# A change to a kernel

A Trainium2 kernel in raw Bass. Each change is traced through the code before it is run; then its result is given, and at the end why.

## The inputs

From the reference program:

~~~python
D_MODEL = 1024
BATCH = 1
SEQ = 1024
DEPTH = 1
DEC_BATCH = 8
DEC_SEQ = 16
PAST_LEN = 512
CHUNK = 64
MIX_W = D_MODEL // 2
N_BRANCH = 4
CONV_W = 4
EPS = 1e-6
S5_GROUP = 16
S5_GROUPS = MIX_W // S5_GROUP
S5_STATE = 64
GDN_HEADS = 4
GDN_DK = MIX_W // GDN_HEADS
GDN_DV = MIX_W // GDN_HEADS
LRU_BLOCKS = 8
LRU_BW = MIX_W // LRU_BLOCKS
LRU_C = 8.0
SSD_HEADS = 8
SSD_HEADDIM = MIX_W // SSD_HEADS
SSD_GROUPS = 2
SSD_STATE = 128
SSD_CONV_DIM = MIX_W + 2 * SSD_GROUPS * SSD_STATE
N_EXPERTS = 16
N_EXPERT_GROUPS = 4
EXPERTS_PER_GROUP = N_EXPERTS // N_EXPERT_GROUPS
TOP_K = 2
D_EXPERT = D_MODEL // 2
MOE_BLOCK = 128
IN_SPLITS = (MIX_W, 3 * MIX_W, MIX_W, GDN_HEADS, GDN_HEADS, MIX_W, MIX_W, MIX_W, SSD_CONV_DIM, SSD_HEADS, N_BRANCH * D_MODEL)
IN_COLS = sum(IN_SPLITS)
kernel_name = 'hybrid_streaming_encoder_step'
~~~

The reference program's inputs, by name, type and shape:

~~~text
x_prompt: float32 [1, 1024, 1024]
x_sample: float32 [8, 16, 1024]
c_prompt: float32 [1, 1024]
c_sample: float32 [8, 1024]
state_s5_re: float32 [1, 8, 32, 64]
state_s5_im: float32 [1, 8, 32, 64]
state_gdn: float32 [1, 8, 4, 128, 128]
cache_gdn_conv: float32 [1, 8, 3, 1536]
state_lru: float32 [1, 8, 512]
cache_lru_conv: float32 [1, 8, 3, 512]
state_ssd: float32 [1, 8, 8, 64, 128]
cache_ssd_conv: float32 [1, 8, 3, 1024]
norm_mix_w: float32 [1, 1024]
norm_moe_w: float32 [1, 1024]
norm_final_w: float32 [1024]
w_ada: float32 [1, 1024, 6144]
b_ada: float32 [1, 6144]
w_in: float32 [1, 1024, 9232]
s5_a_re: float32 [1, 32, 64]
s5_a_im: float32 [1, 32, 64]
s5_b_re: float32 [1, 32, 64, 16]
s5_b_im: float32 [1, 32, 64, 16]
s5_c_re: float32 [1, 32, 16, 64]
s5_c_im: float32 [1, 32, 16, 64]
s5_log_dt: float32 [1, 32]
s5_d: float32 [1, 512]
s5_w_glu: float32 [1, 512, 512]
gdn_conv_w: float32 [1, 4, 1536]
gdn_a_log: float32 [1, 4]
gdn_dt_bias: float32 [1, 4]
gdn_norm_w: float32 [1, 128]
lru_conv_w: float32 [1, 4, 512]
lru_conv_b: float32 [1, 512]
lru_w_a: float32 [1, 8, 64, 64]
lru_b_a: float32 [1, 512]
lru_w_x: float32 [1, 8, 64, 64]
lru_b_x: float32 [1, 512]
lru_lambda: float32 [1, 512]
ssd_conv_w: float32 [1, 4, 1024]
ssd_conv_b: float32 [1, 1024]
ssd_a_log: float32 [1, 8]
ssd_dt_bias: float32 [1, 8]
ssd_d: float32 [1, 8]
ssd_norm_w: float32 [1, 512]
w_branch: float32 [1, 4, 512, 1024]
w_out: float32 [1, 1024, 1024]
router_w: float32 [1024, 16]
router_bias: float32 [16]
moe_w_gate: float32 [1, 16, 1024, 512]
moe_w_up: float32 [1, 16, 1024, 512]
moe_w_down: float32 [1, 16, 512, 1024]
~~~

## The kernel

This version passes the check below. Parts that the changes do not touch are left out, as marked.

~~~python
import itertools
from contextlib import ExitStack
import numpy as np
import concourse.bass as bass
from concourse import mybir
F32 = mybir.dt.float32
ALU = mybir.AluOpType
ACT = mybir.ActivationFunctionType
AX = mybir.AxisListType
P = 128
D = 1024
KD = D // P
NP_TOK, NSEQ, SLEN = 1024, 8, 16
T = NP_TOK + NSEQ * SLEN
N3 = T // 3
NT = T // P
MIX = D // 2
KM = MIX // P
GH, SH = 4, 8
NE = 16
BLK = 32
NGB = ((2 * T + NE * (BLK - 1)) // BLK + 3) // 4
NST = 2 * NGB
NB = 2 * NST
# ... lines 25 to 33 left out
def _cst(name, n):
    CST[name] = (sum(v[1] for v in CST.values()), n)
_cst("ident", P); _cst("ones", P); _cst("eps", 1)
# ... lines 37 to 40 left out
NCST = sum(v[1] for v in CST.values())
VEC = {}
def _vec(name, n):
    VEC[name] = (sum(v[1] for v in VEC.values()), n)
# ... lines 45 to 49 left out
NVEC = sum(v[1] for v in VEC.values())
# ... lines 51 to 53 left out
def plan_tiles():
# ... lines 55 to 62 left out
    count, at = [0, 0], {}
    for name, m, s in names:
        at[(name, m)] = (s, count[s])
        count[s] += 1
    return at
# ... lines 68 to 84 left out
BLOCK_FORMS = [0, 0, 1, 1, 2, 1, 2, 1]
def block_counts():
# ... lines 87 to 92 left out
    for j in range(1, 5):
        n += 1
        count[("sum", 0, j)] = n
    for b, (e, p, h) in enumerate(BLOCKS):
        for j in (1, 2) if b % 2 == 0 else (3, 4):
            if b // 2 + 1 < len(BLOCKS) // 2:
                n += 1
                count[("sum", b // 2 + 1, j)] = n
        if e < 3:
            done = sum(BLOCK_FORMS[:b % 8])
            for i in range(done, done + BLOCK_FORMS[b % 8]):
# ... lines 104 to 117 left out
HALF = {x: (i, sum(j == i for _, j in HALF_LOADS[:n + 1])) for n, (x, i) in enumerate(HALF_LOADS)}
assert len(HALF) == len(HALF_LOADS)
def visits_after():
    after, slots = {}, {}
    for n, (a, p, hs) in enumerate(VISITS):
        slot = HALF[(a, p, hs[0])][0]
        if slot in slots and n > LOOP_UNITS + 2 and a != "gc":
            after.setdefault(UNIT[slots[slot]], []).append(n)
        slots[slot] = (a, p, hs[-1])
# ... lines 127 to 133 left out
ROUTE_MASK, ROUTE_NBLK, ROUTE_POS, ROUTE_E0, ROUTE_OJ, ROUTE_IDS, ROUTE_IDX, ROUTE_TAB, ROUTE_DST = range(1, 10)
# ... lines 135 to 149 left out
STAGE0 = [sum(len(s) for s in STEPS[:c]) for c in range(NT)]
STEP0 = [[sum(sum(s) for s in STEPS[:c]) + sum(STEPS[c][:st]) for st in range(len(STEPS[c]))] for c in range(NT)]
# ... lines 152 to 154 left out
        last = c == NT - 1
# ... lines 156 to 177 left out
        last = c == NT - 1
# ... lines 179 to 201 left out
def build(nc, A):
    with ExitStack() as ctx:
        def sb(name, shape):
            return ctx.enter_context(nc.sbuf_tensor(name, shape, F32))
        def sem(name):
            return ctx.enter_context(nc.semaphore(name))
# ... lines 208 to 211 left out
        cond = sb("cond", [P, 72])
# ... lines 213 to 224 left out
        arena = sb("arena", [P, ARENA])
# ... lines 226 to 230 left out
        AW = [cut(at, 4096) for at in (0, 4096, 17408, 31232)]
# ... lines 232 to 238 left out
        def bank(b, n=512, w=1):
            return psum[:, 512 * b:512 * b + n]
# ... lines 241 to 244 left out
        def c_(name, a=0, n=None):
            o, w = CST[name]
            return cst[:, o + a:o + a + (w if n is None else n)]
        def v_(name, a=0, n=1):
            return vec[:, VEC[name][0] + a:VEC[name][0] + a + n]
        ident, ones = c_("ident"), c_("ones")
# ... lines 251 to 277 left out
        k_act = sem("k_act"); k_dve = sem("k_dve"); l_a = sem("l_a"); l_m = sem("l_m"); l_done = sem("l_done")
        a_wb = sem("a_wb")
        a_wt = sem("a_wt"); a_wc = sem("a_wc"); a_uc = sem("a_uc"); a_v = sem("a_v"); a_ve = sem("a_ve")
        a_ca = sem("a_ca"); a_k = sem("a_k"); a_dd = sem("a_dd"); a_s = sem("a_s"); a_y = sem("a_y")
        a_g = sem("a_g"); a_gs = sem("a_gs"); a_fin = sem("a_fin")
        m_r = sem("m_r"); m_sc = sem("m_sc");
        u_sums = sem("u_sums"); u_fill = sem("u_fill"); u_ev = sem("u_ev"); u_add = sem("u_add")
        u_st = [sem("u_st%d" % i) for i in range(3)]
        y_st = sem("y_st"); y_in = sem("y_in")
# ... lines 287 to 295 stand in the diff
        class Steps:
            def __init__(self, eng, own):
                self.eng, self.own, self.n = eng, own, {}
            def tell(self, ins, s):
                ins.then_inc(s, 1)
                self.n[s.name] = self.n.get(s.name, 0) + 1
            def then(self, ins, s=None):
                s = self.own if s is None else s
# ... lines 304 to 324 left out
        def load_pair(sp, a, i, h=0):
            slot = HALF[(a, i, h)][0]
            sp.dma_start(WH[slot], A[a][i // 2][:, 2048 * (i % 2):2048 * (i % 2 + 1)]).then_inc(s_slot[slot], 16)
# ... lines 328 to 330 left out
        def wait_pair(eng, a, i, h=0):
            slot, n = HALF[(a, i, h)]
            eng.wait_ge(s_slot[slot], 16 * (n + 1))
            return WH[slot]
# ... lines 335 to 360 left out
        fold = cond[:, 0:9]
# ... lines 362 to 389 left out
        STATE = QKV[:, 8:12, 0:NP_TOK].rearrange("p j (b h v) -> p j b h v", b=2, h=GH)
# ... lines 391 to 399 left out
        sCA = [cut(at, CAW).rearrange("p (w q l c) -> p w q l c", w=2, q=4, c=32) for at in (Rs, 17408)]
        sUC = [cut(at, T).rearrange("p (q h n) -> p q h n", q=4, h=2) for at in (Rs + CAW, 17408 + CAW)]
# ... lines 402 to 435 left out
        WSET = 31232
        wset = [cut(0, 12288), cut(WSET, 12288)]
        xg = [cut(12288, D), cut(13312, D)]
        xT = [cut(14336, D), cut(15360, D)]
        esg, ehid, ehT = cut(16384, 256), cut(16896, 256), cut(17408, 256)
# ... lines 441 to 452 left out
        gsig = [cut(at, 2 * NH).rearrange("p (m t) -> p m t", m=2) for at in (28928, 30080, 26624, 27776)]
        gsum = [cut(25472, 2 * NH).rearrange("p (m t) -> p m t", m=2), rows[:, 0:2 * NH].rearrange("p (m t) -> p m t", m=2)]
        bP0, bE1, bE2 = [late_partial[0], s5c[:, 0:NQ4]], late_partial[1], late_partial[2]
        block_forms = [[[cut(at + 576 * (3 * h + j), 576).rearrange("p (k t) -> p k t", k=2) for j in range(3)] for h in range(2)]
                       for at in (31232, 22016, 31232, 12800)]
# ... lines 458 to 461 left out
        YM = {k: cut(at, KM * T).rearrange("p (k t) -> p k t", k=KM) for k, at in Y_AT.items()}
# ... lines 463 to 481 left out
        n_sq, used = GH + NT, GH - 1
        for name, m, terms in (("gdn_ss", 0, 0), ("ssd_ss", 0, KM)):
            root_no[(name, m)] = len(root_no)
            sq_no[(name, m)] = list(range(n_sq, n_sq + terms))
            for i in range(terms):
                if i < terms - 1:
                    used += 1
                    sq_reader[n_sq + i] = (s_sq_used, used)
# ... lines 490 to 493 left out
        def pe_tile(pe, name, m, w, src, K):
# ... lines 495 to 497 left out
            for n in range(3):
                if n == 2:
                    yield
# ... lines 501 to 521 left out
        def ada_cols(b, at, stage):
            for m in range(4):
                last = nc.tensor.matmul(bank(b)[:, at + 9 * m:at + 9 * (m + 1)], stage[:, P * m:P * (m + 1)], fold,
# ... lines 525 to 544 left out
        def dve_conv(V, n, d, dst, wname, wt, ntile, bias=None):
# ... lines 546 to 549 left out
            for k in range(4):
                a, b, w = d[:, k:k + NP_TOK], cb_seq(d)[:, :, k:k + SLEN], v_(wname, k * ntile + wt)
                if k == 0 and bias is None:
                    nc.vector.tensor_scalar(dst[:, 0:NP_TOK], a, w, None, ALU.mult)
                    V.then(nc.vector.tensor_scalar(ds, b, w, None, ALU.mult))
                elif k == 0:
# ... lines 556 to 573 left out
        def pe_blocks(pe):
            def product(b, i, w, x):
                if b == 0 and i in (2, 5):
                    freed(pe, "glu", 2 + (i == 5))
                elif i == 0 and b > 1:
                    pe.wait_ge(b_sum, 7 * (b - 1))
                elif i == 1:
                    pe.wait_ge(u_ev, 7 * len(UNITS) + b)
                elif i and b:
# ... lines 583 to 586 left out
            for b, (e, p, h) in enumerate(BLOCKS):
# ... lines 588 to 598 left out
                def ready(s, j):
                    if s:
                        pe.wait_ge(u_sums, BLOCK_COUNT[("sum", b // 2, s)])
# ... lines 602 to 604 left out
                ready(2, 2)
                product(b, 1, s2, t2)
                ready(3, 3)
                product(b, 2, s3, lo[:, :, right(h)])
                ready(1, 1)
                product(b, 3, s1, t1)
                product(b, 4, w0[:, 2:4], hi[:, :, left(h)])
                ready(0, 4)
                product(b, 5, w1[:, 2:4], t4)
                ready(4, 0)
# ... lines 615 to 669 left out
        def pe_units(pe, u0, u1):
            def product(i, w, x):
                if i >= 2:
                    pe.wait_ge(u_ev, i - 1)
                for k in range(4):
# ... lines 675 to 677 left out
                    yield
            for u in range(u0, u1):
# ... lines 680 to 687 left out
                yield from product(i, w[:, 0, 0:4], lo[:, :, left(h)])
                yield from product(i + 1, w[:, 0, 4:8], hi[:, :, left(h)])
# ... lines 690 to 695 left out
                yield from product(i + 2, s2, t2)
                yield from product(i + 3, s1, t1)
# ... lines 698 to 701 left out
                yield from product(i + 4, s3, lo[:, :, right(h)])
                if FIRST[u]:
                    pe.wait_ge(u_sums, sums_no(n, 4))
                yield from product(i + 5, s4, hi[:, :, right(h)])
                if new:
                    pe.wait_ge(u_sums, FORMS[(4, h)])
                yield from product(i + 6, w[:, 1, 4:8], t4)
# ... lines 709 to 723 left out
        def act_products(act, i0, i1):
            for i in range(i0, i1):
                u, j = i // 7, i % 7
                a, p, h = UNITS[u]
                if j == 0 and h == 0:
# ... lines 729 to 734 left out
                    if a == "xbc":
                        if p >= 2:
                            act.wait_ge(s_conv, 12 + 2 * (p - 1))
                        elif p == 0:
                            act.wait_ge(s_pstate, 16)
                        first = 12 + 2 * p
                    if a == "xc":
                        act.wait_ge(s_sq_used if p else d_gated, GH - 1 + KM - 1 if p else KM + 1)
                        first = 20 + 2 * p
# ... lines 744 to 748 left out
                if j == 0 and h == 0 and a in ("xbc", "xc"):
                    for e in range(2):
                        d = cb_s[2 * (p % 2) + e] if a == "xbc" else cb_l[2 * p + e]
                        nc.scalar.activation(cb_seq(d)[:, :, 0:3],
                                             hist[:, 24 * (first + e):24 * (first + e + 1)].rearrange("p (b t) -> p b t", t=3), ACT.Copy)
# ... lines 754 to 806 left out
        def store_block(act, j):
            act.wait_ge(e_yd, j + 1)
            act.dma_start(y_rows[j * P:(j + 1) * P, :], yb[j % 2]).then_inc(e_st[j % 2], 16)
        @block.sync
        def _(sp):
            sp.dma_start(cond[:, :], A["cT"]).then_inc(s_const, 16)
            sp.dma_start(cst[:, 0:CST_FIRST], A["cst"][:, 0:CST_FIRST]).then_inc(s_const, 16)
            sp.dma_start(vec[:, :], A["vec"]).then_inc(s_const, 16)
            for i in range(4):
                sp.dma_start(X[:, 2 * i:2 * i + 2, :], A["xT"][:, 2 * i:2 * i + 2, :]).then_inc(s_x[i], 16)
# ... lines 817 to 926 left out
                    load_pair(sp, ("br2", "br0", "out", "out")[e], 3 - i if e == 3 else i)
            sp.wait_ge(s_phase, 3 * 4)
            for i, (t0, w) in enumerate(SLICES):
                sp.dma_start(X[:, :, t0:t0 + w], A["xT"][:, :, t0:t0 + w]).then_inc(s_x[i], 16)
            for name, t in (("hist_out", hist_out), ("s5_out", s5_out), ("lru_out", lru_out)):
                sp.dma_start(A[name], t[:, :]).then_inc(s_out, 16)
            for c, t0 in enumerate(CHUNK_AT):
                sp.wait_ge(m_htok, 2 * c + 2)
# ... lines 935 to 941 stand in the diff
            sp.wait_ge(m_htok, 2 * NT + 1)
            sp.dma_start(gate_rows, gate_t).then_inc(m_grow, 16)
            sp.wait_ge(m_route, ROUTE_E0)
            def part_expert(j, i):
                e = sp.value_load(eint[:, 0, NST * i + j:NST * i + j + 1], min_val=0, max_val=NE - 1)
# ... lines 947 to 996 stand in the diff
                sp.dma_start(A["yT"][:, :, c * P:(c + 1) * P], hd(yg[s][1], 8)).then_inc(s_out, 16)
            sp.wait_ge(s_out, 16 * (3 + NT))
        @block.tensor
        def _(pe):
            pe.wait_ge(s_const, 16 * 3)
            pe.wait_ge(o_acc, KD)
            for c in range(NT):
                last = nc.tensor.matmul(bank(0)[:, c:c + 1], acc_a[:, P * c:P * (c + 1)], ones[:, 0:1], start=True, stop=True)
# ... lines 1005 to 1014 left out
            for n in range(3):
                for j in range(3):
                    c = 3 * n + j
                    last = nc.tensor.matmul(bank(3 + n)[:, P * j:P * (j + 1)], rs_a[:, c:c + 1].to_broadcast([P, P]), ident,
# ... lines 1019 to 1066 left out
            def spread(dst, r, t0):
                g = slice(r // 32 * 32, r // 32 * 32 + 32)
                return nc.tensor.matmul(dst, ident[g, r:r + 1].to_broadcast([32, P]), rows[g, t0:t0 + P], start=True, stop=True)
# ... lines 1070 to 1076 left out
            for c in range(NT):
# ... lines 1078 to 1091 left out
                nc.tensor.transpose(bank(2)[:, 0:96], rows[0:96, t0:t0 + P], ident[0:96, 0:96]).then_inc(c_bc, 1)
# ... lines 1093 to 1097 left out
                for h in range(GH):
                    nc.tensor.transpose(bank(5)[:, hs[h]], ck(4 + h), ident)
# ... lines 1100 to 1103 left out
                for h in range(GH):
                    last = nc.tensor.transpose(bank(2)[:, hs[h]], ck(8 + h), ident)
# ... lines 1106 to 1122 left out
                for lv, steps in enumerate(STEPS[c], 1):
                    n, at = STAGE0[c] + lv - 1, STEP0[c][lv - 1]
                    if lv == SOLVE:
                        pe.wait_ge(c_xt, 2 * (n + 1) + 3 * c)
                        for f in range(2):
                            pe.wait_ge(c_x, 2 * at - 1 + f)
# ... lines 1129 to 1139 left out
                        for i in range(steps):
                            if i:
                                pe.wait_ge(c_x, 2 * (at + i))
# ... lines 1143 to 1151 left out
                    for f in range(2):
                        if lv > 1:
                            pe.wait_ge(c_x, 2 * at - 1 + f)
                        for e in range(2):
                            last = nc.tensor.transpose(bank(3 + f)[:, hs[e]], gXT[2 * f + e], ident)
# ... lines 1157 to 1167 left out
                    for i in range(steps):
                        for f in range(2):
                            if i:
                                pe.wait_ge(c_x, 2 * (at + i) - 1 + f)
# ... lines 1172 to 1178 left out
                        if lv == SOLVE - 1 and not sample and i == 0:
                            pe.wait_ge(c_lk, n + 2)
                            for f in range(2):
                                for e in range(2):
                                    last = nc.tensor.transpose(bank(3 + f)[:, hs[e]], cLK[SOLVE % 2][:, hs[2 * f + e]], ident)
# ... lines 1184 to 1216 left out
                else:
                    for a in hs:
                        nc.tensor.matmul(bank(5)[:, a], cPS[:, a], ident, start=True, stop=False)
# ... lines 1220 to 1245 left out
            def spread_roots(f):
# ... lines 1247 to 1249 left out
                for i in range(3):
                    h, n = root_place(f, i)
                    g = slice(32 * h, 32 * h + 32)
                    last = nc.tensor.matmul(pset(s)[:, i, :], ident[g, 32 * h:32 * h + 1].to_broadcast([32, P]),
# ... lines 1254 to 1272 left out
            for c in range(NT):
# ... lines 1274 to 1282 left out
                nc.tensor.transpose(bank(3)[:, 256:336], rows[0:80, t0:t0 + P], ident[0:80, 0:80])
                for g in range(2):
                    nc.tensor.matmul(bank(3)[:, g * P:(g + 1) * P], xk(4 + g), xk(6 + g), start=True, stop=True)
                for g in range(2):
                    nc.tensor.transpose(bank(4)[:, g * P:(g + 1) * P], xk(4 + g), ident)
                for m in range(KM):
                    last = nc.tensor.transpose(bank(5)[:, m * P:(m + 1) * P], xk(m), ident)
# ... lines 1290 to 1305 left out
                for h in range(SH):
# ... lines 1307 to 1312 left out
                    else:
                        last = nc.tensor.matmul(y, dTMP[:, 64 * h:64 * h + 64], ident, start=False, stop=True)
# ... lines 1315 to 1362 left out
            for i in range(4):
# ... lines 1364 to 1366 left out
                for k in range(16):
                    last = nc.tensor.transpose(psum[:, 1024 + k * P:1024 + (k + 1) * P], wb[:, k * P:(k + 1) * P], ident)
# ... lines 1369 to 1448 left out
            def slice_scores(i):
                pe.wait_ge(o_lgc, i + 1)
                n, at = ((112, 128), (112, 0), (16, 256))[i]
                nc.tensor.transpose(bank(7)[:, at:at + n], olg[0:n, 0:P], ident[0:n, 0:n]).then_inc(m_r, 1)
            def half_rows(i, h):
# ... lines 1454 to 1457 left out
                for k in range(4):
                    last = nc.tensor.transpose(bank(5 + u % 2)[:, P * k:P * (k + 1)], HT[:, 4 * (h % 2) + k, t0:t0 + P], ident)
                last.then_inc(m_ht, 1)
# ... lines 1461 to 1489 left out
            nc.tensor.transpose(bank(5)[0:72, 0:P], mod_g, ident).then_inc(m_turn, 1)
            def x_rows(v0, v1):
                for v in range(v0, v1):
                    c, u = v // 2, 2 * NT + 1 + v
                    pe.wait_ge(m_htok, u - 1)
                    for k in range(4):
                        last = nc.tensor.transpose(bank(5 + u % 2)[:, P * k:P * (k + 1)],
                                                   X[:, 4 * (v % 2) + k, c * P:(c + 1) * P], ident)
                    last.then_inc(m_ht, 1)
            pe.wait_ge(m_route, ROUTE_MASK)
            for c in range(NT):
                last = nc.tensor.transpose(psum[0:16, P * c:P * (c + 1)], picked[:, 16 * c:16 * c + 16], ident)
            last.then_inc(m_turn, 1)
            x_rows(0, 7)
            pe.wait_ge(m_route, ROUTE_NBLK)
            nc.tensor.matmul(bank(7)[0:16, 200:201], c_("before")[0:16], ecol[:, 1:2], start=True, stop=True).then_inc(m_turn, 1)
            pe.wait_ge(m_route, ROUTE_POS)
            for c in range(NT):
                nc.tensor.transpose(bank(7)[:, 16 * c:16 * c + 16], cum_row[0:16, c * P:(c + 1) * P], ident[0:16, 0:16])
# ... lines 1509 to 1511 left out
            pe.wait_ge(m_route, ROUTE_OJ)
# ... lines 1513 to 1519 left out
            pe.wait_ge(m_route, ROUTE_IDS)
            nc.tensor.matmul(bank(4)[:, P:P + NGB], ids[0:96 + NGB], fold_j[0:96 + NGB], start=True, stop=True).then_inc(m_turn, 1)
            x_rows(15, 18)
            def turn_block(j):
                pe.wait_ge(e_x[j % 2], 16 * (j // 2 + 1))
                if j:
                    pe.wait_ge(e_xc, j)
                for k in range(KD):
# ... lines 1528 to 1571 stand in the diff
                    pe.wait_ge(f_e, s - 3)
                    pe.wait_ge(f_w, s - 3)
                for k in range(KD):
                    last = nc.tensor.matmul(bank(2 * (s % 4) + k // 4)[:, P * (k % 4):P * (k % 4 + 1)],
                                            yg[s][0][:, k * P:(k + 1) * P], fdg[s % 2], start=True, stop=True)
                last.then_inc(f_t, 1)
        @block.scalar
        def _(act):
            S = Steps(act, s_act)
            act.wait_ge(s_const, 16 * 3)
            act.wait_ge(s_zero, 1)
            nc.scalar.activation(condp.rearrange("p (k s) -> p k s", k=KD)[:, :, 0:9],
                                 cond[:, :].rearrange("p (k s) -> p k s", k=KD), ACT.Silu).then_inc(s_cond, 1)
# ... lines 1585 to 1601 left out
            at = 0
            def take(n):
                nonlocal at
                act_products(act, at, at + n)
                at += n
            act.wait_ge(s_rest, 16 * 4)
            for m in range(13):
# ... lines 1609 to 1612 left out
                if m:
                    act.wait_ge(s_conv, m)
                    S.then(nc.scalar.activation(QKV[:, m - 1, :], QKV[:, m - 1, :], ACT.Silu))
# ... lines 1616 to 1639 left out
            def evict(c, tag):
                take(max(GDN_COUNT[(c, tag)] // 4 - (tag in LAGGED) - at, 0))
# ... lines 1642 to 1705 left out
            def act_silu(m):
                act.wait_ge(s_conv, 12 + m + 1)
                nc.scalar.activation(XBC[:, m, :], XBC[:, m, :], ACT.Silu)
            def act_silu_y(a, m):
                act.wait_ge(u_add, 7 * (UNIT[(a, m // 2, 1)] + 1))
                return nc.scalar.activation(Y[:, m, :], Y[:, m, :], ACT.Silu)
            take(7 * LOOP_UNITS + 7 - at)
# ... lines 1713 to 1731 left out
            def act_mid(key):
                take(mid0 + MID_COUNT[key] // 4 - at)
# ... lines 1734 to 1766 left out
            take(7 * LRU_UNITS[0] - at)
            act.wait_ge(s_conv, 24)
            for pair in range(2):
# ... lines 1770 to 1794 left out
                take(7 * LRU_UNITS[pair + 1] - at)
            def act_chunks(i):
# ... lines 1797 to 1802 left out
                for q in range(4):
                    for k in range(4):
# ... lines 1805 to 1809 left out
                        if k % 2:
                            yield
            s50 = 7 * UNIT[("gate0", 0, 0)]
            def evict(i, tag):
                take(s50 + S5_COUNT[(i, tag)] // 4 - at)
            take(7 * UNIT[("ua", 1, 0)] + 2 - at)
            for _ in act_chunks(0):
                take(1)
            take(s50 - at)
            for i in range(4):
# ... lines 1820 to 1840 left out
                chunks = act_chunks(i + 1) if i < 3 else iter(())
# ... lines 1842 to 1875 left out
            def act_squares(i, m0, m1):
                for m in range(m0, m1):
# ... lines 1878 to 1883 left out
                    else:
                        if m >= 3:
                            act.wait_ge(o_acc, KD + q - 1)
                        elif i:
# ... lines 1888 to 1910 left out
            def act_half(i, h):
                u = HALF0[i] + h
                c = u // 2
                act.wait_ge(m_ht, u + 1)
# ... lines 1915 to 1951 left out
            for h in range(2):
                act_half(2, h)
            act.wait_ge(m_turn, TURN_GATE)
            nc.scalar.activation(gate_t, bank(5)[0:72, 0:P], ACT.Copy).then_inc(m_htok, 1)
            for v in range(2 * NT):
                c, u = v // 2, 2 * NT + 1 + v
                act.wait_ge(m_ht, u)
                nc.scalar.activation(X[:, 4 * (v % 2):4 * (v % 2) + 4, c * P:(c + 1) * P], hd(bank(5 + u % 2), 4),
                                     ACT.Copy).then_inc(m_htok, 1)
# ... lines 1961 to 1970 stand in the diff
                    act.wait_ge(f_y[2 + s % 2], 16 * (s // 2))
                for i in range(1 if j == NST - 1 else 2):
                    for h in range(2):
                        last = nc.scalar.activation(yr[s % 2][64 * i + 32 * b:64 * i + 32 * b + 32, 512 * h:512 * (h + 1)],
# ... lines 1975 to 1992 stand in the diff
                if 1 <= s < NT + 1:
                    i = s - 1
                    act.wait_ge(o_rs, UP_RS + i + 1)
                    if i >= 2:
                        act.wait_ge(f_t, i - 1)
                    nc.scalar.activation(fdg[i % 2], ident, ACT.Identity, scale=frs[:, i:i + 1]).then_inc(f_d, 1)
                if s >= 2:
                    i = s - 2
# ... lines 2001 to 2012 left out
        def _(pool):
# ... lines 2014 to 2016 left out
            def forms(h, dst):
                t1, t2, t4 = dst
                F.then(add(t1, lo[:, :, right(h)], lo[:, :, left(h)], ALU.subtract))
                yield
                F.then(add(t2, hi[:, :, right(h)], t1, ALU.subtract))
                yield
                F.then(add(t4, hi[:, :, left(h)], t2, ALU.subtract))
                yield
            def form_in_place(h):
                F.then(add(lo[:, :, right(h)], hi[:, :, right(h)], lo[:, :, right(h)], ALU.subtract))
            def sums(n):
# ... lines 2028 to 2031 left out
                yield
                F.then(add(s2, s1, w[:, 0, 0:4], ALU.subtract))
                yield
                F.then(add(s3, w[:, 0, 0:4], w[:, 1, 0:4], ALU.subtract))
                yield
                F.then(add(s4, w[:, 0, 4:8], s2, ALU.subtract))
                yield
# ... lines 2039 to 2056 left out
            for u in range(len(UNITS)):
# ... lines 2058 to 2064 left out
                then = itertools.repeat(0)
                if u == LOOP_UNITS:
                    then = forms(1, tforms[1])
                elif LAST[u] and u + 1 < len(UNITS):
# ... lines 2069 to 2094 left out
            def block_form(e, h, j):
# ... lines 2096 to 2099 left out
                elif j == 2:
                    F.then(add(t2, hi[:, :, right(h)], t1, ALU.subtract))
                elif j == 4:
# ... lines 2103 to 2105 left out
            def block_sum(n, j):
# ... lines 2107 to 2110 left out
                elif j == 2:
                    F.then(add(s2, s1, w0[:, 0:2], ALU.subtract))
                elif j == 3:
# ... lines 2114 to 2126 left out
            for b, (e, p, h) in enumerate(BLOCKS):
# ... lines 2128 to 2134 left out
                if e < 3 and BLOCK_FORMS[b % 8]:
                    if e < 2:
                        pool.wait_ge(y_in, 16 * (e + 2))
                    done = sum(BLOCK_FORMS[:b % 8])
                    for i in range(done, done + BLOCK_FORMS[b % 8]):
# ... lines 2140 to 2146 left out
            pool.wait_ge(m_route, ROUTE_IDX)
            def sample_rows(s):
                pool.wait_ge(e_ya, 2 * (s + 1) + (s == NGB - 1))
# ... lines 2150 to 2152 left out
            for j in range(NGB):
                if j >= 2:
                    pool.wait_ge(e_xt, j - 1)
                if j == 2:
                    pool.wait_ge(m_route, ROUTE_DST)
                if j >= 4:
                    sample_rows(j - 4)
                pool.indirect_dma_start(out=xg[j % 2], out_offset=None, in_=h_rows, in_offset=bass.IndirectOffsetOnAxis(
                    ap=idxi[:, j:j + 1], axis=0)).then_inc(e_x[j % 2], 16)
# ... lines 2162 to 2176 left out
        def _(dve):
# ... lines 2178 to 2182 left out
            V.then(tt(fold, ident[:, 0:9], ident[:, 32:41], ALU.add))
            V.then(tt(fold, fold, ident[:, 64:73], ALU.add))
            V.then(tt(fold, fold, ident[:, 96:105], ALU.add))
# ... lines 2186 to 2269 left out
            for c in range(NT):
# ... lines 2271 to 2301 left out
                V.then(tt(XTALL, ident.unsqueeze(1).unsqueeze(1).to_broadcast([P, 2, 2, P]),
# ... lines 2303 to 2309 left out
                for lv, steps in enumerate(STEPS[c], 1):
                    if lv < len(STEPS[c]):
                        V.then(masked(lv + 1), c_lk)
                    if lv == SOLVE:
                        for f in range(2):
                            dve.wait_ge(c_p, 2 * (STAGE0[c] + lv - 1) + 1 + f)
                            tt(hd(cPS[:, 256 * f:256 * (f + 1)], 2), by(ident, 2), hd(bank(5 * f)[:, 0:256], 2),
# ... lines 2317 to 2338 left out
                else:
                    wait_load(dve, "gdn_state", 0)
                    dve.wait_ge(c_us, c + 1)
                    for h in range(GH):
                        V.then(tt(hd(cUM[:, 256 * (h % 2):256 * (h % 2 + 1)], 2), by(cU[:, h * P:(h + 1) * P], 2), over(half, P),
                                  ALU.mult), c_um)
                        old = STATE[:, :, :, h, :]
                        decay = cEG[:, h * P + SLEN - 1:(h + 1) * P:SLEN].rearrange("p (j b) -> p j b", b=2)
                        V.then(tt(old, old, decay.unsqueeze(3).to_broadcast([P, 4, 2, P]), ALU.mult))
                        dve.wait_ge(c_s, c + h + 2)
                        new = hd(psum[:, 0:2048], 4)[:, :, 256 * (h % 2):256 * (h % 2 + 1)].rearrange("p j (b v) -> p j b v", b=2)
                        V.then(tt(old, old, new, ALU.add), c_ss)
# ... lines 2351 to 2499 left out
            def dve_recurrence(m):
                a, b, r = l_aa[m % 2], l_i[m % 2], l_r[m % 2]
                first = slice(NP_TOK, T, SLEN)
                dve.wait_ge(l_a, m + 1 + 2 * (m // 2 + 1))
                V.then(tt(b, b, r, ALU.mult))
                V.then(tt(lruc[:, 16:24], a[:, first], v_("lru_h0", 8 * m, 8), ALU.mult))
                V.then(tt(b[:, first], b[:, first], lruc[:, 16:24], ALU.add))
                V.then(nc.vector.memset(a[:, first], 0.0))
# ... lines 2508 to 2511 left out
            for m in range(4):
                a, b, r = l_aa[m % 2], l_i[m % 2], l_r[m % 2]
                first = slice(NP_TOK, T, SLEN)
# ... lines 2515 to 2537 left out
            def dve_masks():
# ... lines 2539 to 2543 left out
                V.then(nc.vector.tensor_copy(hd(sID4, 4), by(ident[0:32, 0:32], 4)))
# ... lines 2545 to 2637 left out
            tt(fold_j, ident[:, 0:NGB], ident[:, 32:32 + NGB], ALU.add)
            V.then(tt(hist[:, 552:552 + NGB], ident[:, 64:64 + NGB], ident[:, 96:96 + NGB], ALU.add))
# ... lines 2640 to 2691 left out
            V.then(tt(hd(picked, 36), hd(picked, 36), over(grp[:, 36:72], 4), ALU.mult), m_route)
# ... lines 2693 to 2705 left out
            V.then(ts(ecol[:, 1:2], ecol[:, 0:1], ROUND, None, ALU.subtract), m_route)
# ... lines 2707 to 2710 left out
            V.then(ts(cmpB[0:16, 0:NB], c_("block", 0, NB)[0:16], ecol[:, 2:3], None, ALU.is_ge), m_route)
# ... lines 2712 to 2718 left out
            V.then(nc.vector.tensor_copy(eint[:, 0, :], erow[:, 0, :]), m_route)
# ... lines 2720 to 2731 left out
            V.then(tt(a4[:, 1], a4[:, 1], over(rtmp[:, 0:NT], NGB), ALU.mult), m_route)
# ... lines 2733 to 2740 left out
            V.then(nc.vector.tensor_copy(ids[0:96 + NGB], bank(4)[0:96 + NGB, 0:P]), m_route)
# ... lines 2742 to 2745 left out
            V.then(tt(idxi, dstf[:, 0, :], bank(4)[:, P:P + NGB], ALU.add), m_route)
            for k in range(2):
                V.then(ts(posf[:, NT * k + NC7:NT * k + NT], c_("token", 0, 1), float(P * k), None, ALU.add))
            V.then(nc.vector.tensor_copy(posi, posf), m_route)
            V.then(nc.vector.tensor_copy(dstf[:, 1, :], idxi))
            V.then(stt(out=dstf[:, 0, :], in0=dstf[:, 0, :], scalar=-float(P) / 2048.0, in1=dstf[:, 1, :], op0=ALU.mult, op1=ALU.add))
            V.then(ts(dstf[:, 1, :], dstf[:, 1, :], NP_TOK - 0.5, float(1 << 20), ALU.is_lt, ALU.mult))
            V.then(stt(out=dstf[:, 0, :], in0=dstf[:, 0, :], scalar=-float(NP_TOK), in1=dstf[:, 1, :], op0=ALU.add, op1=ALU.add))
            V.then(nc.vector.tensor_copy(dsti, dstf[:, 0, :]), m_route)
            def dve_down(j):
                if j == 0:
# ... lines 2757 to 2776 stand in the diff
            dve.wait_ge(m_grow, 16 * (2 + NSEQ))
            for s in range(NT + 2):
                if s < NT:
                    c = CHUNKS[s]
                    y0, y1 = yg[s]
                    xc = X[:, :, c * P:(c + 1) * P]
                    dve.wait_ge(f_y[s % 4], 32 * (s // 4 + 1) + (16 * (NGB // 2) if s % 4 >= 2 else 0))
                    if c < NT - 1:
                        V.then(stt(out=hd(y0, 8), in0=hd(y0, 8), scalar=w12[:, 0, c:c + 1], in1=xc, op0=ALU.mult, op1=ALU.add))
# ... lines 2786 to 2806 left out
def _constants():
# ... lines 2808 to 2812 left out
    put("ident", np.eye(P))
# ... lines 2814 to 2832 left out
def kernel(**inputs):
# ... lines 2834 to 2845 left out
    arr["xT"] = np.ascontiguousarray(np.concatenate([i["x_prompt"].reshape(NP_TOK, D), i["x_sample"].reshape(P, D)])
# ... lines 2847 to 2932 left out
~~~

## The check

Each version is built for the chip and then run in the instruction-level simulator with its race detector on. The run must end, and the outputs must be finite and agree with the reference within bounds. A version can fail by a data race, a semaphore race, a deadlock, NaN or inf, wrong values, a read of memory that it has not written, or a refusal by the build. The simulator fills memory that was never written with NaN and refuses most reads of bytes that still belong to an earlier tile.

## Change 1, to the kernel above

~~~diff
--- before.py
+++ after.py
@@ -287,9 +287,9 @@
         m_route = sem("m_route"); m_turn = sem("m_turn")
         m_ht = sem("m_ht"); m_htok = sem("m_htok"); m_hst = [sem("m_hst%d" % i) for i in range(2)];
         m_or = sem("m_or");
-        e_wg, e_wu, e_wd = [[sem("e_w%s%d" % (w, i)) for i in range(2)] for w in "gud"]; e_x = [sem("e_x%d" % i) for i in range(2)]
-        e_xt = sem("e_xt"); e_xc = sem("e_xc"); e_g = sem("e_g"); e_u = sem("e_u"); e_sg = sem("e_sg"); e_hid = sem("e_hid")
-        e_ht = sem("e_ht"); e_htc = sem("e_htc"); e_d = sem("e_d"); e_ya = sem("e_ya"); e_yd = sem("e_yd")
+        e_w = [[sem("e_w%d%d" % (s, q)) for q in range(2)] for s in range(3)]; e_x = [sem("e_x%d" % i) for i in range(2)]
+        e_xt = sem("e_xt"); e_xc = sem("e_xc"); e_p = [sem("e_p%d" % s) for s in range(3)]; e_sg = sem("e_sg"); e_hid = sem("e_hid")
+        e_ht = sem("e_ht"); e_htc = sem("e_htc"); e_ya = sem("e_ya"); e_yd = sem("e_yd")
         e_st = [sem("e_st%d" % i) for i in range(2)]
         f_y = [sem("f_y%d" % i) for i in range(4)]; f_f = sem("f_f"); f_t = sem("f_t"); f_d = sem("f_d")
         f_e = sem("f_e"); f_w = sem("f_w"); m_grow = sem("m_grow")
@@ -935,7 +935,7 @@
                 sp.dma_start(h_rows[t0:t0 + P, :], htok[c % 2]).then_inc(m_hst[c % 2], 16)
                 if c == 3:
                     sp.wait_ge(o_fill, 3 * KD)
-                    for at, done in ((0, e_wg), (4096, e_wu)):
+                    for at, done in ((0, e_w[0]), (4096, e_w[1])):
                         for q in range(2):
                             a = at + 2048 * q
                             sp.dma_start(wset[0][:, a:a + 2048], A["moe"][0][:, a:a + 2048]).then_inc(done[q], 16)
@@ -947,50 +947,55 @@
                 return A["moe"][bass.ds(e, 1)].rearrange("a p c -> (a p) c")
             first = [part_expert(0, i) for i in range(2)]
             e0 = sp.value_load(eint[:, 0, 0:1], min_val=0, max_val=NE - 1)
-            for at, done in ((0, e_wg), (4096, e_wu)):
+            for at, done in ((0, e_w[0]), (4096, e_w[1])):
+                for q in range(2):
+                    a = at + 2048 * q
+                    sp.wait_ge(done[q], 16)
+                    sp.dma_start(wset[0][:, a:a + 2048], first[0][:, a:a + 2048], cond=(e0 > 0)).then_inc(done[q], 16)
+            for at, done in ((0, e_w[1]), (4096, e_w[2])):
                 for q in range(2):
                     a = at + 2048 * q
                     sp.dma_start(wset[1][:, a:a + 2048], first[1][:, a:a + 2048]).then_inc(done[q], 16)
-            for at, done in ((0, e_wg), (4096, e_wu)):
-                for q in range(2):
-                    a = at + 2048 * q
-                    sp.wait_ge(done[q], 32)
-                    sp.dma_start(wset[0][:, a:a + 2048], first[0][:, a:a + 2048], cond=(e0 > 0)).then_inc(done[q], 16)
-            sp.wait_ge(m_ht, 2 * NT)
-            for q in range(2):
-                a = 8192 + 2048 * q
-                sp.dma_start(wset[0][:, a:a + 2048], first[0][:, a:a + 2048]).then_inc(e_wd[q], 16)
-            sp.wait_ge(m_route, ROUTE_IDX)
-            for q in range(2):
-                a = 8192 + 2048 * q
-                sp.dma_start(wset[1][:, a:a + 2048], first[1][:, a:a + 2048]).then_inc(e_wd[q], 16)
             sp.wait_ge(m_grow, 16)
             grow = gate_rows.rearrange("(s k) f -> s (k f)", s=9)
             sp.dma_start(gate_p, grow[0:1].to_broadcast([P, D])).then_inc(m_grow, 16)
             sp.wait_ge(m_route, ROUTE_TAB)
-            now = None
+            def part_load(i, at, q, expert, done, changed=None):
+                a = at + 2048 * q
+                if changed is None:
+                    sp.dma_start(wset[i][:, a:a + 2048], expert[:, a:a + 2048]).then_inc(done[q], 16)
+                else:
+                    sp.dma_start(wset[i][:, a:a + 2048], expert[:, a:a + 2048], cond=(changed > 0)).then_inc(done[q], 16)
+            old, now = None, (first, (None, None))
             for j in range(NST + 1):
                 then = None
                 if j + 1 < NST:
                     then = ([part_expert(j + 1, i) for i in range(2)],
                             [sp.value_load(eint[:, 1, NST * i + j + 1:NST * i + j + 2], min_val=0, max_val=1) for i in range(2)])
-                    for at, used, done in ((0, e_g, e_wg), (4096, e_u, e_wu)):
-                        for q in range(2):
-                            sp.wait_ge(used, 2 * j + q + 1)
-                            for i in range(2):
-                                a = at + 2048 * q
-                                sp.dma_start(wset[i][:, a:a + 2048], then[0][i][:, a:a + 2048], cond=(then[1][i] > 0)).then_inc(done[q], 16)
-                if 1 <= j < NST:
+                for q in range(2):
+                    sp.wait_ge(e_p[0], 2 * j + q + 1)
+                    if then:
+                        part_load(0, 0, q, then[0][0], e_w[0], then[1][0])
+                    if j == 0:
+                        part_load(1, 8192, q, now[0][1], e_w[0])
+                    elif j >= 2:
+                        part_load(1, 8192, q, old[0][1], e_w[0], old[1][1])
+                if then:
                     for q in range(2):
-                        sp.wait_ge(e_d, 2 * (j - 1) + q + 1)
-                        for i in range(2):
-                            a = 8192 + 2048 * q
-                            sp.dma_start(wset[i][:, a:a + 2048], now[0][i][:, a:a + 2048], cond=(now[1][i] > 0)).then_inc(e_wd[q], 16)
+                        sp.wait_ge(e_p[1], 2 * j + q + 1)
+                        part_load(0, 4096, q, then[0][0], e_w[1], then[1][0])
+                        part_load(1, 0, q, then[0][1], e_w[1], then[1][1])
+                if j < NST:
+                    for q in range(2):
+                        sp.wait_ge(e_p[2], 2 * j + q + 1)
+                        if then:
+                            part_load(1, 4096, q, then[0][1], e_w[2], then[1][1])
+                        part_load(0, 8192, q, now[0][0], e_w[2], now[1][0])
                 if j == 2:
                     sp.wait_ge(m_grow, 32)
                     for b in range(NSEQ):
                         sp.dma_start(gate_s[SLEN * b:SLEN * (b + 1)], grow[b + 1:b + 2].to_broadcast([SLEN, D])).then_inc(m_grow, 16)
-                now = then
+                old, now = now, then
             for s, c in enumerate(CHUNKS):
                 sp.wait_ge(f_e, s + 1)
                 sp.wait_ge(f_w, s + 1)
@@ -1528,44 +1533,60 @@
                     last = nc.tensor.transpose(bank(2 + k // 4)[:, P * (k % 4):P * (k % 4 + 1)],
                                                xg[j % 2][:, k * P:(k + 1) * P], ident)
                 last.then_inc(e_xt, 1)
-            def down_step(j):
-                pe.wait_ge(e_htc, j + 1)
-                if j >= 2:
-                    pe.wait_ge(e_ya, j - 1)
+            def rows_in(w, i, j, q):
+                x = xT[j // 2 % 2]
+                for k in range(4 * q, 4 * q + 4):
+                    for h in range(2):
+                        o, a = 64 * i + 32 * h, P * k + 64 * i + 32 * (j % 2)
+                        last = nc.tensor.matmul(bank(w)[o:o + 32, 0:256], x[:, a:a + 32],
+                                                wset[i][:, 4096 * w + 512 * k + 256 * h:4096 * w + 512 * k + 256 * (h + 1)],
+                                                start=(k == 0), stop=(k == KD - 1))
+                    yield last
+            def rows_out(i, j, q):
+                for k in (2 * q, 2 * q + 1):
+                    for h in range(2):
+                        o, a = 64 * i + 32 * h, P * (k % 2) + 64 * i + 32 * (k // 2)
+                        last = nc.tensor.matmul(bank(6 + j % 2)[o:o + 32], ehT[:, a:a + 32],
+                                                wset[i][:, 8192 + 1024 * k + 512 * h:8192 + 1024 * k + 512 * (h + 1)],
+                                                start=(k == 0), stop=(k == 3))
+                    yield last
+                    yield last
+            def slot_loads(s, j):
+                if s == 0:
+                    return 32 + sum(16 * (n + 1 < NST) + 16 * (n == 0 or 2 <= n <= NST) for n in range(j))
+                if s == 1:
+                    return 48 + 32 * j
+                return 16 + sum(16 * (n + 1 < NST) + 16 for n in range(j))
+            def slot(s, j, first, second):
                 for q in range(2):
-                    pe.wait_ge(e_wd[q], 32 * (j + 1))
-                    for k in (2 * q, 2 * q + 1):
-                        for i in range(2):
-                            for h in range(2):
-                                o, a = 64 * i + 32 * h, P * (k % 2) + 64 * i + 32 * (k // 2)
-                                last = nc.tensor.matmul(bank(6 + j % 2)[o:o + 32], ehT[:, a:a + 32],
-                                                        wset[i][:, 8192 + 1024 * k + 512 * h:8192 + 1024 * k + 512 * (h + 1)],
-                                                        start=(k == 0), stop=(k == 3))
-                    last.then_inc(e_d, 1)
+                    pe.wait_ge(e_w[s][q], slot_loads(s, j))
+                    for a, b in itertools.zip_longest(first(q), second(q)):
+                        last = b if b is not None else a
+                    last.then_inc(e_p[s], 1)
+            def none(q):
+                return iter(())
             turn_block(0)
-            for j in range(NST):
-                pe.wait_ge(e_xc, j // 2 + 1)
-                x = xT[j // 2 % 2]
-                for w, ready, s in ((0, e_wg, e_g), (1, e_wu, e_u)):
-                    for q in range(2):
-                        pe.wait_ge(ready[q], 32 * (j + 1) + 16)
-                        for k in range(4 * q, 4 * q + 4):
-                            for i in range(2):
-                                for h in range(2):
-                                    o, a = 64 * i + 32 * h, P * k + 64 * i + 32 * (j % 2)
-                                    last = nc.tensor.matmul(bank(w)[o:o + 32, 0:256], x[:, a:a + 32],
-                                                            wset[i][:, 4096 * w + 512 * k + 256 * h:4096 * w + 512 * k + 256 * (h + 1)],
-                                                            start=(k == 0), stop=(k == KD - 1))
-                        last.then_inc(s, 1)
+            for j in range(NST + 2):
+                if j < NST:
+                    pe.wait_ge(e_xc, j // 2 + 1)
+                    if j:
+                        pe.wait_ge(e_sg, j)
+                slot(0, j, (lambda q: rows_in(0, 0, j, q)) if j < NST else none, (lambda q: rows_out(1, j - 2, q)) if j >= 2 else none)
+                if 1 <= j <= NST:
+                    pe.wait_ge(e_hid, j)
+                    for k in range(2):
+                        last = nc.tensor.transpose(bank(4)[:, k * P:(k + 1) * P], ehid[:, k * P:(k + 1) * P], ident)
+                    last.then_inc(e_ht, 1)
+                if j < NST:
+                    slot(1, j, lambda q: rows_in(1, 0, j, q), lambda q: rows_in(0, 1, j, q))
                 if j % 2 and j + 1 < NST:
                     turn_block((j + 1) // 2)
-                if j:
-                    down_step(j - 1)
-                pe.wait_ge(e_hid, j + 1)
-                for k in range(2):
-                    last = nc.tensor.transpose(bank(4)[:, k * P:(k + 1) * P], ehid[:, k * P:(k + 1) * P], ident)
-                last.then_inc(e_ht, 1)
-            down_step(NST - 1)
+                if 1 <= j <= NST:
+                    pe.wait_ge(e_htc, j)
+                    if j >= 3:
+                        pe.wait_ge(e_ya, j - 2)
+                if j <= NST:
+                    slot(2, j, (lambda q: rows_out(0, j - 1, q)) if j else none, (lambda q: rows_in(1, 1, j, q)) if j < NST else none)
             for s in range(NT):
                 pe.wait_ge(f_d, s + 1)
                 if s >= 4:
@@ -1961,10 +1982,10 @@
             def act_turned(j):
                 act.wait_ge(e_xt, j + 1)
                 if j >= 2:
-                    act.wait_ge(e_u, 4 * (j - 1))
+                    act.wait_ge(e_p[2], 4 * (j - 1))
                 nc.scalar.activation(xT[j % 2], psum[:, 1024:2048], ACT.Copy).then_inc(e_xc, 1)
             def act_down(j):
-                act.wait_ge(e_d, 2 * (j + 1))
+                act.wait_ge(e_p[0], 2 * (j + 3))
                 s, b = j // 2, j % 2
                 if s >= 2:
                     act.wait_ge(e_st[s % 2], 16 * (s // 2))
@@ -1975,18 +1996,18 @@
                                                     bank(6 + b)[64 * i + 32 * h:64 * i + 32 * h + 32], ACT.Copy)
                 last.then_inc(e_ya, 1)
             act_turned(0)
-            for j in range(NST):
-                act.wait_ge(e_g, 2 * (j + 1))
-                if j:
-                    act.wait_ge(e_hid, j)
-                nc.scalar.activation(esg, bank(0)[:, 0:256], ACT.Silu).then_inc(e_sg, 1)
+            for j in range(NST + 2):
+                if j >= 2:
+                    act_down(j - 2)
+                if j < NST:
+                    act.wait_ge(e_p[1], 2 * (j + 1))
+                    if j:
+                        act.wait_ge(e_hid, j)
+                    nc.scalar.activation(esg, bank(0)[:, 0:256], ACT.Silu).then_inc(e_sg, 1)
                 if j % 2 and j + 1 < NST:
                     act_turned((j + 1) // 2)
-                if j >= 3 and j % 2:
-                    store_block(act, (j - 3) // 2)
-                if j:
-                    act_down(j - 1)
-            act_down(NST - 1)
+                if j >= 4 and j % 2 == 0:
+                    store_block(act, (j - 4) // 2)
             nc.scalar.activation(small[:, 352:353], c_("eps"), ACT.Sqrt)
             store_block(act, NGB - 1)
             for s in range(NT + 2):
@@ -2757,20 +2778,20 @@
                     dve.wait_ge(m_grow, 32)
                 if j == NGB - 1:
                     dve.wait_ge(e_ya, NST - 1)
-                    dve.wait_ge(e_d, 2 * NST)
+                    dve.wait_ge(e_p[0], 2 * (NST + 2))
                     for h in range(2):
                         last = nc.vector.tensor_copy(yr[j % 2][96:P, 512 * h:512 * (h + 1)], bank(7)[64 + 32 * h:96 + 32 * h])
                     last.then_inc(e_ya, 1)
                 dve.wait_ge(e_ya, 2 * (j + 1) + (j == NGB - 1))
                 tt(yb[j % 2], yr[j % 2], gate_p, ALU.mult).then_inc(e_yd, 1)
             for j in range(NST):
+                if j >= 3 and j % 2:
+                    dve_down((j - 3) // 2)
                 dve.wait_ge(e_sg, j + 1)
-                dve.wait_ge(e_u, 2 * (j + 1))
+                dve.wait_ge(e_p[2], 2 * (j + 1))
                 if j:
                     dve.wait_ge(e_ht, j)
                 tt(ehid, esg, bank(1)[:, 0:256], ALU.mult).then_inc(e_hid, 1)
-                if j and j % 2 == 0:
-                    dve_down(j // 2 - 1)
                 dve.wait_ge(e_ht, j + 1)
                 nc.vector.tensor_copy(ehT, bank(4)[:, 0:256]).then_inc(e_htc, 1)
             dve_down(NGB - 1)
~~~

### Trace

1. The diff, in order.
- Semaphores: e_wg/e_wu/e_wd become e_w[slot][q]; e_g, e_u, e_d become e_p[0..2].
- Sync, c == 3: preload of wset[0] gate and up, now on e_w[0] and e_w[1].
- Sync, first loads: conditional reload of wset[0] gate/up; wset[1] gate on e_w[1], up on e_w[2]; the down loads move into the loop.
- Sync loop: slot 0 = set 0 gate plus set 1 down; slot 1 = set 0 up plus set 1 gate; slot 2 = set 1 up plus set 0 down.
- Tensor: rows_in, rows_out, slot_loads, slot; loop to NST + 2; banks 0, 1, 4, 6, 7.
- Scalar: act_turned, act_down, loop order, store_block timing.
- Vector: waits on e_p, dve_down moved.

2. Constants. T = 1152, so 2T + 16·31 = 2800; 2800 // 32 = 87; (87 + 3) // 4 = 22. NGB = 22, NST = 44, NB = 88.

3. Do the load counts agree, per half q?
- Slot 0: the preload gives 16 and the reload 32, and slot_loads(0, 0) = 32. At sync j = 0 come gate for step 1 (+16) and set 1 down (+16): 64 = slot_loads(0, 1). At j = 1 only gate: 80. At j = 2 gate and down: 112. At j = 43 there is no `then`, only down; at j = 44 only down. The formula adds 16·(n+1<44) + 16·(n==0 or 2≤n≤44), the same terms.
- Slot 1: 16 + 16 + 16 = 48, then 32 per step while `then` exists; 48 + 32j matches through j = 43.
- Slot 2: the first up of set 1 gives 16 = slot_loads(2, 0). Sync j = 0 adds up (16) and down of set 0 (16): 48. At j = 43 only down is added, and PE's slot(2, 44) asks the sum over n = 0..43, which includes it. The counts close.

4. Is each wait met only by its full total? Sync issues the j loads after e_p[s] reaches 2j+q+1, and PE increments that after the wait for all earlier loads on e_w[s][q]. So all prior increments have landed before new ones are issued. Before the loop, the e0 reload waits `sp.wait_ge(done[q], 16)`, and only then are the set 1 loads issued on e_w[1]. These can be in flight together with the reload on e_w[1], but PE waits for the full 48, the sum of all three. No intermediate value is waited on.

5. Does the right data sit in each half? rows_out(1, j-2) runs in slot 0 at PE step j. Set 1 down for step 0 is loaded at sync j = 0 after e_p[0] ≥ q+1, unconditionally, and first read at PE j = 2, with slot_loads(0, 2) = 80 covering it. For step 1, sync j = 2 loads old[0][1]. Old at j = 2: initially old None, now = step 0; at the end of j = 0 old = step 0, now = step 1; at the end of j = 1 old = step 1. So j = 2 loads step 1 with changed[1], read at PE j = 3, slot_loads(0, 3) = 112. At PE j = 2 the reader is step 0, whose weights are still there. Last: sync j = 44 holds old = step 43, read at PE j = 45. Correct.
Set 0 down: sync j = 0 uses `now[1][0]` = None, so unconditional step 0; read at PE slot(2, 1). At sync j = 43 now = step 43; read at PE j = 44.
At j = 44 `now` is None, `then` is None, and `j < NST` is false, so now is not indexed. Sync waits e_p[0] ≥ 90 at most; it actually waits 2·44 + q + 1 ≤ 90, and PE posts slot 0 for j = 0..45, reaching 92. No shortage.

6. Overwrites of halves in use. Slot 0 half q of set 0 gate and set 1 down is rewritten after e_p[0] ≥ 2j+q+1, posted on the last matmul of that half. Each MATMUL completes in program order by the Trainium skill's TensorE page, so the one increment covers both interleaved streams. For q = 0, rows_out reads k = 0, 1: columns 8192..10239, exactly half 0; rows_in reads k = 0..3: 0..2047 or 4096..6143. Good. In `slot`, zip_longest over four yields each: rows_out yields last twice per k, so 4 against 4; `last = b if b is not None else a` takes b, issued after a. But rows_out yields the same instruction twice: its second yield issues nothing, so is b the last issued? At the fourth pair in slot 0, a = rows_in k issues, then b resumes after the first yield of the second k and returns the old instruction without issuing. The fourth a is issued after b's last instruction, yet `last = b`.

7. Following that: in slot 0, first = rows_in(0, 0), second = rows_out(1). Pairs: (k0, K0), (k1, K0 again), (k2, K1), (k3, K1 again). The increment on K1's last matmul precedes rows_in's k = 3 matmuls (two, h = 0, 1) in issue order, for every j from 2 to 43. So e_p[0] for q = 0 fires before the reading of gate columns 1536..2047 (k = 3), and for q = 1 before k = 7.
Sync then issues `part_load(0, 0, q, then[0][0], …)` over wset[0][:, 0:2048], while the two k = 3 matmuls may still be reading. Nothing else orders that DMA against them: its only other wait is the earlier slots' e_p. This is a write-after-read race on wset[0] columns 1536..2047, first at j = 2. The DMA is conditional on changed > 0, but the access stands for a detector where the condition is taken. In slot 2, first = rows_out, second = rows_in, so b is the last issued and closes. Slot 1 closes too.

8. Do other consumers of e_p[0] matter? act_down waits e_p[0] ≥ 2(j+3), for rows_out j at PE j+2, whose last matmul carries the increment; fine. Silu waits e_p[1], posted later on PE than all gate matmuls of set 0, so bank 0 is complete.

9. Bank hazards. Bank 0: slot 0 at j waits e_sg ≥ j, so the Silu of j-1 has ended. Bank 1: slot 1 of step j writes bank 1 after `pe.wait_ge(e_hid, j)`, the read of step j-1. Bank 4: transposes at j ≥ 2 rewrite after e_hid ≥ j, and vector wrote ehT before the next ehid in program order; e_hid of j comes after the bank 4 copy of j-1 on the in-order vector queue, with e_htc waited by PE at the previous step.
Banks 6/7: rows_out(0, j-1) waits e_ya ≥ j-2, the drain of step j-3 of the same parity. Set 0 writes partitions 0..63 in slot 2 of step j+1, set 1 writes 64..127 in slot 0 of step j+2. At the same time act_down(j-3) reads the other bank's parity. Closes.

10. ehT overwritten too early? rows_out(1, j-2) in slot 0 at PE j reads ehT of step j-2; vector writes step j-1 after e_ht ≥ j, which is posted by the transpose following that slot 0. Closes. Vector's ehid of j waits e_ht ≥ j. Turned xT: act_turned(j) waits e_p[2] ≥ 4(j-1), after step 2j-3, the last user of that copy. Closes. Turned banks 2 and 3 wait e_xc ≥ j.

11. Deadlock check at j = 2. Scalar runs act_down(0) on e_p[0] ≥ 6, PE slot 0 of j = 2, which needs e_sg ≥ 2, from Scalar j = 1: present. PE j = 3 slot 2 needs e_ya ≥ 1: present. Vector dve_down(0) at j = 3 needs e_ya ≥ 2, Scalar's act_down(1) at j = 3, which needs e_p[0] ≥ 8, PE slot 0 of j = 3, needing e_sg ≥ 3 only. store_block(0) at Scalar j = 4 needs e_yd ≥ 1; given. At the tail act_down(43) writes one i, and the vector takes bank 7 on e_p[0] ≥ 92, which is reached.

12. Forecast. Counts, data placement and progress hold. The remaining fault is slot 0's early increment: from j = 2 the tick sits on a rows_out matmul while two rows_in matmuls reading wset[0] follow it, and the sync load into those columns is released by that tick alone. DMA latency may well hide it in values, but nothing orders the two accesses, so the detector is expected to name a data race first wherever a conditional load is taken.

Verdict before the run: it fails with a data race (chance of passing: 12 in 100).

### Result

The version failed with a data race.

~~~text
RaceCondition: Single-core race (core 0)
WRITE(arena) without proper synchronization with prior op READ(arena) which is PE instruction #5044, but this WRITE is only synchronized with PE instructions through #5043. The current op is SDMA packets on HWDGE queue of SP (qSPDynamicHW) engines 0,1,2,3,4,5,6,7,8,9,10,11,12,13,14,15 (#299 on engine 0).
Prior Instruction I-15198 :  PE Matmult out=[dt.float32@psum_set:[[4096, 32], [1, 256]]] in=[dt.float32@arena_set+1536:[[46080, 128], [1, 256]], dt.float32@arena_set+15776:[[46080, 128], [1, 32]]] start_tensor_calc=False stop_tensor_calc=False tile_size=(128, 32) tile_position=(0, 0) 
Current Instruction I-1246 :  SP DMACopy out=[dt.float32@arena_set:[[46080, 128], [1, 2048]], R64[SP_bcreg0_lo:SP_bcreg0_hi]] in=[dt.float32@in_moe_set:R[SP_tmp_1244][[12288, 128], [1, 2048]], R64[SP_bcreg0_lo:SP_bcreg0_hi]] queue=qSPDynamicHW mode=Copy oob_is_err=False cce_op=AluOpType.bypass single_packet=False ant_dge_precooked=True  update:S[e_w00]+=16
~~~

## Trying a fix

Steps 6 and 7 found it: PE #5044 reads `wset[0]` from column 1536 (k = 3, h = 0), while the SP load of columns 0 to 2047, ticking `e_w00`, is ordered only through #5043. `rows_out` must make its fourth yield carry the newest matmul; `slot` then attaches `e_p[0]` correctly.

~~~diff
--- before.py
+++ after.py
@@ -1550,6 +1550,5 @@
                                                 wset[i][:, 8192 + 1024 * k + 512 * h:8192 + 1024 * k + 512 * (h + 1)],
                                                 start=(k == 0), stop=(k == 3))
-                    yield last
-                    yield last
+                        yield last
             def slot_loads(s, j):
                 if s == 0:
~~~

`rows_out` now issues one matmul before each of its four yields, so in slot 0 the fourth b follows both k = 3 or k = 7 matmuls of `rows_in` and carries the tick. Slot 2 still ends on `rows_in`; lone streams also end on their last matmul. Pair counts, load totals and banks stay unchanged. The risk is a later fault that the abort at step 2 hid, in left-out waits or the tail; the recounted handshakes show none. Chance of passing: 85 in 100.

The patched version passed the check.

The run confirms that moving the yield into the h loop closes the race and that no later fault was hidden from the check; it was not run on a chip. The patch cures the fault: the tick is now on the half's last matmul. It gives up nothing of the change, and no other slot needs mending. The forecast's "the abort at step 2" is false: offset 15776 is 15360 + 384 + 32, so j mod 4 = 3.

## Why change 1 failed

By the code's `last.then_inc(e_p[s], 1)` and the message, an increment covers instructions only up to its carrier, so where the tick alone releases an overwrite, its carrier has to be the last read of the old bytes or be issued after it. Before the change one loop issued the half's matmuls and `last.then_inc(s, 1)` followed the newest of them.

On a chip the accesses are equally unordered, since the PSUM page says attached updates fire on that instruction's completion. DMA latency may hide it; not run.

The trace in hindsight. Step 7 decided it, prepared by the end of step 6.

False, step 6, and withdrawn by its own last sentences and step 7: "posted on the last matmul of that half" and "so the one increment covers both interleaved streams". Neither holds in slot 0 for j from 2 to 43.

Too loose, step 9: "act_down(j-3) reads the other bank's parity". The parity fits rows_out(1, j-2) in slot 0 of PE step j, but up to j = 43 that drain has already ended there: the slot waits for `e_sg` ≥ j, and Scalar issues act_down(j-3) before the Silu that brings that tick. For rows_out(0, j-1) in slot 2, j-3 and j-1 share a bank; the wait `pe.wait_ge(e_ya, j - 2)` protects it, and the drain that can overlap is act_down(j-2).

Too loose, step 8: "posted later on PE than all gate matmuls of set 0, so bank 0 is complete". The Silu also reads partitions 64 to 127, which rows_in(0, 1) writes in slot 1. Bank 0 is complete because the slot 1 tick follows those matmuls as well.

False, step 11: "needing e_sg ≥ 3 only". Slot 0 at j = 3 also waits for e_xc ≥ 2 and e_w[0][q] ≥ 112.

Step 7's "first at j = 2" is the first exposed step; the reported pair has j mod 4 = 3, so the j = 2 load was likely skipped by its condition. The columns that step 7 names are those of q = 0; for q = 1 the exposed ones are 3584..4095. At j = 43 the tick is early too, but no gate load follows it. The message settles that the detector objects. The pass of the patched version supports the load counts and progress of steps 3 and 11 in the simulator only.

To carry over. When two generators are interleaved and one semaphore increment is attached to the returned instruction, list the issue order of the final pair: a generator that yields an old instruction again can leave the increment ahead of accesses it should cover.
